# A change to a kernel

A Trainium2 kernel in raw Bass. Each change is traced through the code before it is run; then its result is given, and at the end why.

## The inputs

From the reference program:

~~~python
D_MODEL = 1024
BATCH = 1
SEQ = 512
DEPTH = 1
N_META = 16
MIX_WIDTH = D_MODEL
POOL_WIDTH = MIX_WIDTH // 2
POOL_WINDOWS = (2, 4, 8, 16)
N_POOL_GROUPS = 4
POOL_GROUP = POOL_WIDTH // N_POOL_GROUPS
GLA_HEADS = 4
GLA_VDIM = MIX_WIDTH - POOL_WIDTH
GLA_HEAD_V = GLA_VDIM // GLA_HEADS
GLA_KDIM = GLA_VDIM // 2
GLA_HEAD_K = GLA_KDIM // GLA_HEADS
GATE_RANK = 16
GATE_NORMALIZER = 16.0
CHUNK = 64
N_GROUPS = 4
EXPERTS_PER_GROUP = 4
N_EXPERTS = N_GROUPS * EXPERTS_PER_GROUP
TOP_K_IN_GROUP = 2
EXPERT_HIDDEN = D_MODEL // 4
EPS = 1e-6
IN_COLS = POOL_WIDTH + 2 * GLA_KDIM + 2 * GLA_VDIM + GATE_RANK
SPLIT_POINTS = (POOL_WIDTH,
                POOL_WIDTH + GLA_KDIM,
                POOL_WIDTH + 2 * GLA_KDIM,
                POOL_WIDTH + 2 * GLA_KDIM + GLA_VDIM,
                POOL_WIDTH + 2 * GLA_KDIM + 2 * GLA_VDIM)
DEPTH_2 = 2
HEAD_DIM = 64
N_HEADS_TOTAL = D_MODEL // HEAD_DIM
N_SB_HEADS = N_HEADS_TOTAL // 4
N_DIL_GROUPS = len(DIL_GROUPS)
def setup_inputs(seed=0):
    out = dict(first_inputs(seed))
    for name, value in second_inputs(seed + 1).items():
        if name != "x":
            out[name + "_2"] = value
    return out
def setup_inputs(seed=0):
    import zlib
    import numpy as np
    out = dict(_drawn_inputs(seed))
    spreads = {}
    factors = {'b_router_group': 4.066, 'b_router_expert': 6.707}
    for name, (base, spread) in spreads.items():
        noise = np.random.default_rng([zlib.crc32(name.encode()), seed]).standard_normal(out[name].shape)
        drawn = base * np.exp(spread * noise) if base else spread * noise
        out[name] = __import__('jax').numpy.asarray(drawn.astype(out[name].dtype))
    for name, factor in factors.items():
        out[name] = (out[name] * factor).astype(out[name].dtype)
    return out
~~~

## The kernel

This version passes the check below. Parts that the changes do not touch are left out, as marked.

~~~python
from contextlib import ExitStack
import numpy as np
import concourse.bass as bass
from concourse import mybir
F32 = mybir.dt.float32
F32R = mybir.dt.float32r
BF16 = mybir.dt.bfloat16
I32 = mybir.dt.int32
U32 = mybir.dt.uint32
ALU = mybir.AluOpType
ACT = mybir.ActivationFunctionType
AX = mybir.AxisListType.X
P = 128
T = 512
D = 1024
DC = D // P
TB = T // P
META = 16
L = META + T
POOL_WINDOWS = (2, 4, 8, 16)
GATE_RANK = 16
GLA_HEADS, GLA_K, GLA_V, CHUNK = 4, 64, 128, 64
N_CHUNK = T // CHUNK
N_GROUPS, PER_GROUP = 4, 4
N_EXPERTS = N_GROUPS * PER_GROUP
ROUTES = N_GROUPS + N_EXPERTS
TOP_K = 2
EXPERT_HIDDEN = D // 4
OVERFLOW = (T * TOP_K) // (P + 1)
TILES = N_EXPERTS + OVERFLOW
GU_PANELS = 4
TILE_PANELS = GU_PANELS + EXPERT_HIDDEN // P
EPS = 1e-6
DEPTH_2 = 2
HEAD = 64
SLOTS = 4
DILATIONS = (1, 4, 16)
WINDOWS = (128, 512, 2048)
ROPE_DIM = HEAD // 4
ROPE_THETA = 500000.0
D_FF = 2816
FF_GROUPS = (8, 8, 6)
MASKED = -1e30
RAW = 3
SPLIT = 3
AHEAD = 2
EARLY = 16
PANEL = DC * P
def matrix_panels(rows, cols, k_groups=None, width=P):
    out, r = [], 0
    for kc in k_groups or (rows // P,):
        for c in range(0, cols, width):
            out.append((r, kc * P, c, min(width, cols - c)))
        r += kc * P
    return out
# ... lines 56 to 71 left out
def ffn_order(gate, up, down, groups):
    out, j = [], 0
    for g, n in enumerate(groups):
        for i in range(n):
            out += [(gate, j), (up, j)]
            j += 1
        out += [(down, g * DC + m) for m in range(DC)]
    return out
def weight_order():
# ... lines 81 to 96 left out
    return o
class Engine:
    def __init__(self, sem):
        self.sem, self.count, self.ops, self.reached = sem, 0, [], {}
        self.last = None
    def wait(self, *marks):
        for m in marks:
            if m is None:
                continue
            if isinstance(m, list):
                self.wait(*m)
                continue
            sem, value = m
            if self.reached.get(id(sem), 0) < value:
                self.reached[id(sem)] = value
                self.ops.append(lambda e, s=sem, v=value: e.wait_ge(s, v))
    def run(self, make, *marks):
        self.wait(*marks)
        self.ops.append(make)
    def do(self, make, *marks):
        self.wait(*marks)
        self.count += 1
        self.ops.append(lambda e: make(e).then_inc(self.sem, 1))
        self.last = (self.sem, self.count)
        return self.last
    def only_if(self, condition, others):
        def emit(e):
            with e.If(condition(e)):
                for op in others.ops:
                    op(e)
        self.ops.append(emit)
def build(nc, dram, out):
    matrices, order = weight_matrices(), weight_order()
    stack = ExitStack()
    with stack:
        def sb(where, name, shape, dt=F32):
            return where.enter_context(nc.sbuf_tensor(name, shape, dt))
        def sem(name):
            return stack.enter_context(nc.semaphore(name))
        pe, act, dve, pool = (Engine(sem(f"{n}_done")) for n in ("pe", "act", "dve", "pool"))
        sync = Engine(sem("sync_unused"))
        bank_l = [stack.enter_context(nc.psum_tensor(f"bank_l{i}", [P, 512], F32)) for i in range(2)]
        bank_s = stack.enter_context(nc.psum_tensor("bank_s", [P, 3, 512], F32))
        bank_t = [stack.enter_context(nc.psum_tensor(f"bank_t{i}", [P, 512], F32)) for i in range(2)]
        bank_o = stack.enter_context(nc.psum_tensor("bank_o", [P, 512], F32))
        free_l, free_s, free_t, free_o = [[], []], [[], [], []], [[], []], [[]]
        x = sb(stack, "x", [P, DC, T])
        xg_hi = sb(stack, "xg_hi", [P, DC, L], F32R)
        xg_lo = sb(stack, "xg_lo", [P, DC, L], F32R)
        rstd = sb(stack, "rstd", [P, T])
        squares = sb(stack, "squares", [P, 2, T])
        square_sum = sb(stack, "square_sum", [P, T])
        w_raw = sb(stack, "w_raw", [P, RAW, PANEL])
        w_hi = sb(stack, "w_hi", [P, SPLIT, PANEL], F32R)
        w_lo = sb(stack, "w_lo", [P, SPLIT, PANEL], F32R)
        n_gain = 3 + 3 * DEPTH_2 + 1
        gains = sb(stack, "gains", [P, n_gain * DC])
        ident = sb(stack, "ident", [P, P])
        ident_bf = sb(stack, "ident_bf", [P, P], BF16)
        ones = sb(stack, "ones", [P, P])
        strict = sb(stack, "strict", [P, P])
        loads = {}
        def load(name, dst, src):
            s = sem(f"load_{name}")
            sync.ops.append(lambda e: e.dma_start(dst, src).then_inc(s, 16))
            loads[name] = (s, 16)
            return loads[name]
# ... lines 164 to 172 left out
        def gain(g, c):
            return gains[:, g * DC + c:g * DC + c + 1]
# ... lines 175 to 186 left out
        def panel_shape(i):
            name, j = order[i]
            r, rows, c, cols = matrices[name][j]
            return rows // P, cols
# ... lines 191 to 223 left out
        def split_ahead(i):
            while stream["split"] <= min(i + AHEAD, len(order) - 1):
                split_panel()
# ... lines 227 to 253 left out
        def next_l():
            turn["l"] ^= 1
            return turn["l"]
        def next_t():
            turn["t"] ^= 1
            return turn["t"]
# ... lines 260 to 265 left out
        def fence():
            marks = [e.last for e in (pe, act, dve, pool)]
            for e in (act, dve, pool):
                e.wait(*marks)
        def x_product(name, bank=None):
            b = next_l() if bank is None else bank
            kc, cols = panel_shape(stream["next"])
            done = product(name, lambda c: xg_hi[:, c, META:], lambda c: xg_lo[:, c, META:],
                           bank_l[b][0:cols, :], xg_ready, free_l[b])
            state["xg_used"] = done
            return b, done
# ... lines 277 to 290 left out
        def split_x(c, g, written):
            rounded = act.do(lambda e: e.activation(xg_hi[:, c, META:], x[:, c, :], ACT.Copy, scale=gain(g, c)),
                             written, state["xg_used"], xg_ready[c], loads["gains"])
            xg_ready[c] = dve.do(
                lambda e: e.scalar_tensor_tensor(xg_lo[:, c, META:], x[:, c, :], gain(g, c),
                                                 xg_hi[:, c, META:].bitcast(F32), ALU.mult, ALU.subtract),
                written, rounded, state["xg_used"], loads["gains"])
            x_read[c] = (x_read[c] or []) + [rounded, xg_ready[c]]
        def token_rstd():
            summed = pe.do(lambda e: e.matmul(bank_o[:, :], ones[:, :], square_sum[:, :],
                                              start=True, stop=True),
                           sum_mark[0], free_o[0], loads["ones"])
            state["sum_used"] = summed
            logged = act.do(lambda e: e.activation(rstd[:, :], bank_o[:, :], ACT.Ln,
                                                   scale=1.0 / D, bias=eps_col[:, 0:1]),
                            summed, dve.last, eps_ready)
            free_o[0] = logged
            state["rstd"] = act.do(lambda e: e.activation(rstd[:, :], rstd[:, :], ACT.Exp, scale=-0.5), logged)
        eps_col = sb(stack, "eps_col", [P, 1])
        eps_ready = dve.do(lambda e: e.memset(eps_col[:, :], EPS))
        def add_to_x(c, bank, done, factor, g=None, stats=True):
            written = dve.do(
                lambda e: e.scalar_tensor_tensor(x[:, c, :], bank_l[bank][:, :], factor, x[:, c, :],
                                                 ALU.mult, ALU.add),
                done, x_read[c], x_written[c])
            free_l[bank] = written
            x_written[c] = written
            x_read[c] = None
            if stats:
                add_square(c, written)
            if g is not None:
                split_x(c, g, written)
        def split_value(hi, lo, value, marks, free=None):
            rounded = act.do(lambda e: e.activation(hi, value, ACT.Copy), marks, free)
            return dve.do(lambda e: e.tensor_tensor(lo, value, hi.bitcast(F32), ALU.subtract), rounded, free)
# ... lines 326 to 369 left out
        def transpose_to(dst, src, n_out, n_in, t, at, marks):
            return pe.do(lambda e: e.transpose(bank_t[t][0:n_out, at:at + n_in], src, ident[0:n_in, 0:n_in]),
                         marks, loads["ident"])
        def mixer_1():
            with ExitStack() as phase:
# ... lines 375 to 382 left out
                resets = sb(phase, "resets", [P, L])
                gla_mask = sb(phase, "gla_mask", [P, T], I32)
                y_hi = sb(phase, "y1_hi", [P, DC, T], F32R)
                y_lo = sb(phase, "y1_lo", [P, DC, T], F32R)
# ... lines 387 to 532 left out
                    def scale_q(hp, b, done):
                        w = free_l[b] = dve.do(lambda e: e.scalar_tensor_tensor(
                            q_f[:, hp, :], bank_l[b][:, :], GLA_K ** -0.5, rstd[:, :], ALU.mult, ALU.mult),
                            done, state["rstd"])
                        qt_w.append(dve.do(lambda e: e.tensor_tensor(
                            q_f[:, hp, :], q_f[:, hp, :], la[:, hp, META:], ALU.mult), w, exps[hp][0]))
# ... lines 539 to 552 left out
                                ke_ready, v_w, free_s[s])
                        for hp in range(2):
                            src = bank_s[:, s, hp * P:(hp + 1) * P]
                            if n < 0:
                                carry_w[hp][0] = dve.do(lambda e, hp=hp, v=src: e.tensor_copy(
                                    carry[:, hp, 0, :], v), m)
                            else:
                                carry_w[hp][n + 1] = dve.do(lambda e, hp=hp, v=src: e.scalar_tensor_tensor(
                                    carry[:, hp, n + 1, :], carry[:, hp, n, :], decay[:, hp, n:n + 1], v,
                                    ALU.mult, ALU.add), m, carry_w[hp][n], decay_w[hp])
                            free_s[s] = carry_w[hp][n + 1]
                    for n in range(-1, 2):
                        carry_step(n)
                    to_q = x_product("q")
                    for n in range(2, 5):
                        carry_step(n)
                    scale_q(1, *to_q)
                    for n in range(5, N_CHUNK - 1):
                        carry_step(n)
                    zeroed = pool.do(lambda e: e.memset(scores[:, :, :], 0.0))
                    y_w = [None] * DC
                    scores_read = [None, None]
                    o_read, r_read, sq_read = [ke_ready, ke_ready], [kt_w, kt_w], la_w
                    u_read, p_read = None, None
                    def finish_head(h, o_w, o_sq, r_w):
                        z, t = h % 2, next_t()
                        m = pe.do(lambda e: e.matmul(bank_t[t][:, :], ones[:, :], o_square[:, :],
                                                     start=True, stop=True), o_sq, free_t[t])
                        a = act.do(lambda e: e.activation(head_rstd[:, :], bank_t[t][:, :], ACT.Ln,
                                                          scale=1.0 / GLA_V, bias=eps_col[:, 0:1]), m, marks["norm"])
                        free_t[t] = a
                        a = act.do(lambda e: e.activation(head_rstd[:, :], head_rstd[:, :], ACT.Exp, scale=-0.5), a)
                        v = dve.do(lambda e: e.scalar_tensor_tensor(
                            o_f[:, z, :], o_f[:, z, :], vecs[:, 6:7], head_rstd[:, :], ALU.mult, ALU.mult), a, o_w)
                        marks["norm"] = v
                        v = dve.do(lambda e: e.tensor_tensor(o_f[:, z, :], o_f[:, z, :], r_f[:, z, :], ALU.mult),
                                   v, r_w)
                        r_read[z] = v
                        y_w[4 + h] = o_read[z] = split_value(y_hi[:, 4 + h, :], y_lo[:, 4 + h, :], o_f[:, z, :], v)
                        return m
                    marks = {"norm": v_w}
                    pending = None
                    for h in range(GLA_HEADS):
                        hp, po, z = h // 2, 64 * (h % 2), h % 2
                        u_w = both("pool", pool_u[:, :], dst_free=u_read)
                        width, src, cur, flip = 1, pool_u[:, :], u_w, 0
                        while width < POOL_WINDOWS[h]:
                            dst = pool_s[:, flip, :]
                            cur = (pool if width < 4 else dve).do(lambda e, d=dst, s=src, w=width: e.tensor_tensor(
                                d[:, 2 * w - 1:L], s[:, 2 * w - 1:L], s[:, w - 1:L - w], ALU.add),
                                cur, p_read, zeroed)
                            src, width, flip = dst, 2 * width, flip ^ 1
                        dst = pool_s[:, flip, META:L]
                        pooled = dve.do(lambda e, d=dst, s=src, h=h: e.scalar_tensor_tensor(
                            d, s[:, META:L], 1.0 / POOL_WINDOWS[h], pool_u[:, META:L], ALU.mult, ALU.subtract),
                            cur, u_w)
                        t = next_t()
                        for blk in range(TB):
                            m = pe.do(lambda e, a=blk * P, b=(blk + 1) * P, hp=hp, po=po, t=t: e.matmul(
                                bank_t[t][:, a:b], k_f[po:po + 64, hp, META + a:META + b],
                                q_f[po:po + 64, hp, a:b], start=True, stop=True),
                                kt_w[hp], qt_w[hp], free_t[t])
                        scores_w = free_t[t] = dve.do(lambda e, z=z, t=t: e.copy_predicated(
                            scores[:, z, :], gla_mask[:, :], bank_t[t][:, :]),
                            m, zeroed, scores_read[z], loads["gla_mask"])
                        if pending:
                            sq_read = finish_head(*pending)
                        b, done = x_product("r")
                        r_w = free_l[b] = dve.do(lambda e, b=b, z=z: e.tensor_tensor(
                            r_f[:, z, :], bank_l[b][:, :], rstd[:, :], ALU.mult), done, state["rstd"], r_read[z])
                        r_w = act.do(lambda e, z=z: e.activation(r_f[:, z, :], r_f[:, z, :], ACT.Silu), r_w)
                        b = next_l()
                        m = pe.do(lambda e, b=b, d=dst, h=h: e.matmul(bank_l[b][:, :], pool_w[:, h, :], d,
                                                                      start=True, stop=True),
                                  pooled, free_l[b], loads["pool_w"])
                        u_read, p_read = pooled, m
                        sc = vecs[:, 2 + h:3 + h]
                        hi = act.do(lambda e, b=b, h=h, s=sc: e.activation(y_hi[:, h, :], bank_l[b][:, :],
                                                                           ACT.Copy, scale=s), m, loads["vecs"])
                        y_w[h] = free_l[b] = dve.do(lambda e, b=b, h=h, s=sc: e.scalar_tensor_tensor(
                            y_lo[:, h, :], bank_l[b][:, :], s, y_hi[:, h, :].bitcast(F32),
                            ALU.mult, ALU.subtract), hi)
                        for blk in range(TB):
                            pe.run(lambda e, blk=blk, h=h, z=z: e.matmul(
                                bank_o[:, blk * P:(blk + 1) * P], v_tok[:, blk, h * P:(h + 1) * P],
                                scores[:, z, blk * P:(blk + 1) * P], start=(blk == 0), stop=False,
                                skip_group_check=True), scores_w, free_o[0], v_w)
                        for n in range(N_CHUNK):
                            m = pe.do(lambda e, n=n, hp=hp, po=po: e.matmul(
                                bank_o[:, n * CHUNK:(n + 1) * CHUNK], carry[po:po + 64, hp, n, :],
                                q_f[po:po + 64, hp, n * CHUNK:(n + 1) * CHUNK], start=False,
                                stop=(n == N_CHUNK - 1), skip_group_check=True), carry_w[hp][n])
                        scores_read[z] = m
                        o_w = act.do(lambda e, z=z: e.activation(o_f[:, z, :], bank_o[:, :], ACT.Copy), m, o_read[z])
                        o_sq = free_o[0] = act.do(lambda e: e.activation(o_square[:, :], bank_o[:, :], ACT.Square),
                                                  m, sq_read)
                        pending = (h, o_w, o_sq, r_w)
                    finish_head(*pending)
                for m in range(DC):
                    b = next_l()
                    done = product("out", lambda c: y_hi[:, c, :], lambda c: y_lo[:, c, :],
                                   bank_l[b][:, :], y_w, free_l[b])
                    add_to_x(m, b, done, 1.0, 1)
                token_rstd()
        router_bias = sb(stack, "router_bias", [ROUTES, 1])
        load("router_bias", router_bias[:, :], dram["router_bias"])
        x_rows = nc.dram_tensor("x_rows", (T, D), F32, kind="Internal").ap()
        slot_token = nc.dram_tensor("slot_token", (TILES * P, 1), U32, kind="Internal").ap()
        y_rows = nc.dram_tensor("y_rows", (TILES * P, D), F32, kind="Internal").ap()
        load("slot_zeros", slot_token, dram["slot_zeros"])
        def mixture():
            fence()
            with ExitStack() as phase:
                table = sb(phase, "overflow_expert", [1, 8], I32)
                slot_of = sb(phase, "slot_of", [P, TB, TOP_K], U32)
                token_of = sb(phase, "token_of", [P, TILES], U32)
                weight = sb(phase, "weight", [P, TOP_K, TB, 1])
                early_stack = ExitStack()
                w_early = sb(early_stack, "w_early", [P, EARLY, PANEL])
                with ExitStack() as routing:
                    lt = sb(routing, "logits_t", [P, T])
                    xn = sb(routing, "xn", [P, DC, T])
                    rows = sb(routing, "rows", [P, 2, D])
                    lg = sb(routing, "logits", [P, TB, ROUTES])
                    rank = sb(routing, "rank", [P, TB, 4])
                    hot_g = sb(routing, "hot_g", [P, TB, 4])
                    hot = [sb(routing, f"hot{i}", [P, TB, 4]) for i in range(TOP_K)]
                    tmp4 = sb(routing, "tmp4", [P, TB, 4])
                    tmp16 = sb(routing, "tmp16", [P, TB, 4, 4])
                    el = sb(routing, "el", [P, TB, 4])
                    pick = sb(routing, "pick", [P, TB, 4])
                    col = sb(routing, "col", [P, 8, TB, 1])
                    chosen = [sb(routing, f"chosen{i}", [P, TB, N_EXPERTS]) for i in range(TOP_K)]
                    both_c = sb(routing, "both_chosen", [P, TB, N_EXPERTS])
                    slots = sb(routing, "slots", [P, TB, N_EXPERTS])
                    tile_n = sb(routing, "tile_n", [P, 3, N_EXPERTS])
                    numbers = sb(routing, "numbers", [1, OVERFLOW, N_EXPERTS])
                    upto = sb(routing, "upto", [1, OVERFLOW, N_EXPERTS])
                    owner = sb(routing, "owner", [1, OVERFLOW])
                    first_slot = sb(routing, "first_slot", [P, N_EXPERTS])
                    behind = sb(routing, "behind", [P, TB, N_EXPERTS])
                    slot_f = sb(routing, "slot_f", [P, TOP_K, TB, 1])
                    token_id = sb(routing, "token_id", [P, TB], U32)
                    ones16 = sb(routing, "ones16", [P, N_EXPERTS])
                    sync.wait(*[e.last for e in (pe, act, dve, pool)])
                    load("rank", rank[:, :, :], dram["rank"])
                    load("numbers", numbers[:, :, :], dram["numbers"])
                    load("token_id", token_id[:, :], dram["token_id"])
                    load("first_slot", first_slot[:, :], dram["first_slot"])
                    for k, i in enumerate(early_panels):
                        early[i] = (w_early[:, k, :],
                                    load(f"early{k}", w_early[:, k, :], dram["experts"][order[i][1]]))
                    xn_w = []
                    for c in range(DC):
                        xn_w.append(dve.do(lambda e, c=c: e.scalar_tensor_tensor(
                            xn[:, c, :], x[:, c, :], gain(1, c), rstd[:, :], ALU.mult, ALU.mult),
                            state["rstd"], x_written[c]))
                        x_read[c] = (x_read[c] or []) + [xn_w[c]]
                    b_route, done = x_product("route")
                    stored_rows = sem("rows_stored")
                    row_sems = [sem("row_written0"), sem("row_written1")]
                    for blk in range(TB):
                        z = blk % 2
                        marks = []
                        for h in range(2):
                            t = next_t()
                            for c in range(4):
                                m = pe.do(lambda e, t=t, c=c, h=h, blk=blk: e.transpose(
                                    bank_t[t][:, c * P:(c + 1) * P], xn[:, 4 * h + c, blk * P:(blk + 1) * P],
                                    ident[:, :]), xn_w[4 * h + c], free_t[t])
                            marks.append(act.do(lambda e, t=t, h=h, z=z: e.activation(
                                rows[:, z, h * 512:(h + 1) * 512], bank_t[t][:, :], ACT.Copy), m,
                                (row_sems[z], 16) if blk >= 2 else None))
                            free_t[t] = marks[-1]
                        sync.wait(*marks)
                        sync.ops.append(lambda e, blk=blk, z=z: e.dma_start(
                            x_rows[blk * P:(blk + 1) * P, :], rows[:, z, :]).then_inc(row_sems[z], 16))
                    m = free_l[b_route] = dve.do(lambda e: e.tensor_tensor(
                        lt[0:ROUTES, :], bank_l[b_route][0:ROUTES, :], rstd[0:ROUTES, :], ALU.mult),
                        done, state["rstd"])
                    m = dve.do(lambda e: e.tensor_scalar(lt[0:ROUTES, :], lt[0:ROUTES, :], router_bias[:, 0:1],
                                                         None, ALU.add), m, loads["router_bias"])
                    t_logits = next_t()
                    for blk in range(TB):
                        p = pe.do(lambda e, blk=blk: e.transpose(bank_t[t_logits][:, blk * 32:blk * 32 + ROUTES],
                                                                 lt[0:ROUTES, blk * P:(blk + 1) * P],
                                                                 ident[0:ROUTES, 0:ROUTES]), m, free_t[t_logits])
                    m = free_t[t_logits] = dve.do(lambda e: e.tensor_copy(
                        lg[:, :, :], bank_t[t_logits][:, 0:TB * 32].rearrange("p (b r) -> p b r", r=32)[:, :, 0:ROUTES]), p)
                    def chain(make, *marks):
                        return dve.do(make, dve.last, *marks)
                    def wide(v):
                        return v.to_broadcast([P, TB, 4])
                    def first_of(values, peak, dst):
                        chain(lambda e: e.tensor_tensor(tmp4[:, :, :], values, wide(peak), ALU.is_equal))
                        chain(lambda e: e.tensor_tensor(tmp4[:, :, :], tmp4[:, :, :], rank[:, :, :], ALU.mult),
                              loads["rank"])
                        chain(lambda e: e.tensor_reduce(col[:, 7, :, :], tmp4[:, :, :], AX, ALU.max))
                        chain(lambda e: e.tensor_tensor(dst, tmp4[:, :, :], wide(col[:, 7, :, :]), ALU.is_equal))
                    g_l = lg[:, :, 0:N_GROUPS]
                    chain(lambda e: e.tensor_reduce(col[:, 0, :, :], g_l, AX, ALU.max))
                    first_of(g_l, col[:, 0, :, :], hot_g[:, :, :])
                    m = chain(lambda e: e.tensor_tensor(pick[:, :, :], g_l, wide(col[:, 0, :, :]), ALU.subtract))
                    exp_g = act.do(lambda e: e.activation(pick[:, :, :], pick[:, :, :], ACT.Exp), m)
                    e_l = lg[:, :, N_GROUPS:].rearrange("p b (g e) -> p b g e", e=4)
                    def by_group(v):
                        return v.rearrange("p b (g o) -> p b g o", o=1).to_broadcast([P, TB, 4, 4])
                    def by_expert(v):
                        return v.rearrange("p b (o e) -> p b o e", o=1).to_broadcast([P, TB, 4, 4])
                    chain(lambda e: e.tensor_tensor(tmp16[:, :, :, :], e_l, by_group(hot_g[:, :, :]), ALU.mult))
                    chain(lambda e: e.tensor_reduce(el[:, :, :], tmp16[:, :, :, :].rearrange("p b g e -> p b e g"),
                                                    AX, ALU.add))
                    chain(lambda e: e.tensor_reduce(col[:, 2, :, :], el[:, :, :], AX, ALU.max))
                    first_of(el[:, :, :], col[:, 2, :, :], hot[0][:, :, :])
                    chain(lambda e: e.tensor_reduce(col[:, 1, :, :], pick[:, :, :], AX, ALU.add), exp_g)
                    m = chain(lambda e: e.tensor_tensor(pick[:, :, :], el[:, :, :], wide(col[:, 2, :, :]),
                                                        ALU.subtract))
                    exp_e = act.do(lambda e: e.activation(pick[:, :, :], pick[:, :, :], ACT.Exp), m)
                    chain(lambda e: e.scalar_tensor_tensor(el[:, :, :], hot[0][:, :, :], -3e38, el[:, :, :],
                                                           ALU.mult, ALU.add))
                    chain(lambda e: e.tensor_reduce(col[:, 3, :, :], el[:, :, :], AX, ALU.max))
                    first_of(el[:, :, :], col[:, 3, :, :], hot[1][:, :, :])
                    for i in range(TOP_K):
                        chain(lambda e, i=i: e.tensor_tensor(
# ... lines 777 to 807 left out
                    chain(lambda e: e.tensor_tensor(
                        upto[:, :, :], numbers[:, :, :],
                        tile_n[0:1, 1:2, :].to_broadcast([1, OVERFLOW, N_EXPERTS]), ALU.is_ge), loads["numbers"])
                    chain(lambda e: e.tensor_reduce(owner[:, :], upto[:, :, :], AX, ALU.add))
                    chain(lambda e: e.tensor_scalar(
                        table[:, 0:OVERFLOW], owner[:, :], float(N_EXPERTS - 1), None, ALU.min))
                    table_w = chain(lambda e: e.tensor_copy(table[:, OVERFLOW:OVERFLOW + 1],
                                                            tile_n[0:1, 1, N_EXPERTS - 1:N_EXPERTS]))
                    chain(lambda e: e.tensor_tensor(tile_n[:, 2, :], tile_n[:, 1, :], tile_n[:, 0, :], ALU.subtract))
# ... lines 817 to 851 left out
                def stream_panel(products, *marks):
                    i = stream["next"]
                    assert order[i][0] == "experts"
                    stream["next"] += 1
                    split_ahead(i)
                    slot = i % SPLIT
                    pe.wait(split_ready[i], *marks)
                    slot_used[slot] = panel_products(pe, products, w_hi[:, slot, :], w_lo[:, slot, :])
                    return slot_used[slot]
                def panel_products(tensor, products, hi_w, lo_w):
                    for dst, hi, lo, at, first, last in products:
                        for n, (lhs, w) in enumerate(((hi, hi_w), (hi, lo_w), (lo, hi_w))):
                            op = (lambda e, d=dst, a=lhs, v=w[:, at:at + 512], f=first and n == 0,
                                  z=last and n == 2: e.matmul(d, a, v, start=f, stop=z))
                            done = tensor.do(op) if n == 2 else tensor.run(op)
                    return done
                def run_tiles(tag, engines, banks, first_tile, tiles, tile_panel):
# ... lines 869 to 884 left out
                    def split(hi, lo, value, marks, free):
                        rounded = act.do(lambda e: e.activation(hi, value, ACT.Copy), marks, free)
                        return dve.do(lambda e: e.tensor_tensor(lo, value, hi.bitcast(F32), ALU.subtract),
                                      rounded, free)
                    def gather(i):
                        z = i % 2
                        pool.wait(slot_read[z])
                        at = first_tile + i
                        pool.ops.append(lambda e: e.indirect_dma_start(
                            out=x_slot[:, z, :], out_offset=None, in_=x_rows,
                            in_offset=bass.IndirectOffsetOnAxis(ap=token_of[:, at:at + 1], axis=0)
                        ).then_inc(gathered[z], 16))
# ... lines 897 to 909 left out
                    def gate_up(i, j, b):
                        z = i % 2
                        return tile_panel([(bank_l[b][:, :], xt_hi[:, z, c, :], xt_lo[:, z, c, :],
                                            512 * (c % 2), c == 0, c == DC - 1) for c in (2 * j, 2 * j + 1)],
                                          xt_w[z], free_l[b])
                    def transpose_hidden(i):
                        z = i % 2
                        for c in range(2):
                            m = pe.do(lambda e, c=c: e.transpose(bank_s[:, 2, c * P:(c + 1) * P],
                                                                 hidden[:, z, c * P:(c + 1) * P], ident[:, :]),
                                      hidden_w[z], free_s[2])
                        ht_w[z] = free_s[2] = split(ht_hi[:, z, :, :], ht_lo[:, z, :, :],
                                                    bank_s[:, 2, 0:2 * P].rearrange("p (c s) -> p c s", s=P),
                                                    m, ht_read[z])
                        hidden_read[z] = m
                    def down(i):
                        z = i % 2
                        for c in range(2):
                            done = tile_panel([(bank_s[:, h, :], ht_hi[:, z, c, :], ht_lo[:, z, c, :], 512 * h,
                                                c == 0, c == 1) for h in range(2)], ht_w[z], free_s[0], free_s[1])
                        ht_read[z] = done
                        stored_before = (y_stored[z], 16 * (i // 2)) if i >= 2 else None
                        free_s[0] = act.do(lambda e: e.activation(y_slot[:, z, 0:512], bank_s[:, 0, :], ACT.Copy),
                                           done, stored_before)
                        free_s[1] = dve.do(lambda e: e.tensor_copy(y_slot[:, z, 512:], bank_s[:, 1, :]),
                                           done, stored_before)
                        pool.wait(free_s[0], free_s[1])
                        at = (first_tile + i) * P
                        pool.ops.append(lambda e: e.dma_start(y_rows[at:at + P, :],
                                                              y_slot[:, z, :]).then_inc(y_stored[z], 16))
                    gather(0)
                    gather(1)
                    transpose_tokens(0)
                    for i in range(tiles + 1):
                        z = i % 2
                        if i < tiles:
                            b = next_l()
                            gate_up(i, 0, b)
                        if i:
                            transpose_hidden(i - 1)
                        if i < tiles:
                            gate_up(i, 1, b)
                            if i + 1 < tiles:
                                transpose_tokens(i + 1)
                            if i + 2 < tiles:
                                gather(i + 2)
                            gate_up(i, 2, b)
                            done = gate_up(i, 3, b)
                            xt_read[z] = done
                            g = act.do(lambda e, z=z, b=b: e.activation(act_g[:, z, :], bank_l[b][:, 0:hid],
                                                                        ACT.Silu), done, act_read[z])
                            hidden_w[z] = free_l[b] = act_read[z] = dve.do(lambda e, z=z, b=b: e.tensor_tensor(
                                hidden[:, z, :], bank_l[b][:, hid:], act_g[:, z, :], ALU.mult), g, hidden_read[z])
                        if i:
                            down(i - 1)
                    return [(y_stored[0], 16 * ((tiles + 1) // 2)), (y_stored[1], 16 * (tiles // 2))]
                with ExitStack() as stage:
                    y_all_stored = run_tiles("tile", (pe, act, dve, pool), (free_l, free_s, free_t),
                                             0, N_EXPERTS, stream_panel)
                early_stack.close()
                before = [e.last for e in (pe, act, dve, pool)] + y_all_stored
                mains = (pe, act, dve, pool, sync)
                subs = [Engine(sem(f"overflow_{n}")) for n in ("pe", "act", "dve", "pool", "sync")]
                for sub in subs:
                    sub.wait(before)
                with ExitStack() as stage:
                    o_raw = sb(stage, "o_raw", [P, 2, PANEL])
                    o_hi = sb(stage, "o_hi", [P, 2, PANEL], F32R)
                    o_lo = sb(stage, "o_lo", [P, 2, PANEL], F32R)
                    o_arrived = [sem("overflow_arrived0"), sem("overflow_arrived1")]
                    o_order = []
                    for i in range(OVERFLOW + 1):
                        o_order += [(i, j) for j in range(GU_PANELS) if i < OVERFLOW]
                        o_order += [(i - 1, j) for j in range(GU_PANELS, TILE_PANELS) if i]
                    o_state = {"n": 0, "ready": [], "used": [None, None]}
                    o_registers = {}
                    s_pe, s_act, s_dve, s_pool, s_sync = subs
                    def overflow_load(k):
                        tile, part = o_order[k]
                        r = k % 2
                        def dma(e):
                            if tile not in o_registers:
                                o_registers[tile] = e.value_load(table[0:1, tile:tile + 1], min_val=0,
                                                                 max_val=N_EXPERTS - 1)
                            return e.dma_start(o_raw[:, r, :], dram["experts"][
                                bass.ds(o_registers[tile], 1), part, :, :].rearrange("o p w -> (o p) w")
                            ).then_inc(o_arrived[r], 16)
                        if k >= 2:
                            s_sync.wait(o_state["ready"][k - 2])
                        s_sync.ops.append(dma)
                        arrived = (o_arrived[r], 16 * (k // 2 + 1))
                        rounded = s_act.do(lambda e: e.activation(o_hi[:, r, :], o_raw[:, r, :], ACT.Copy),
                                           arrived, o_state["used"][r])
                        o_state["ready"].append(s_dve.do(lambda e: e.tensor_tensor(
                            o_lo[:, r, :], o_raw[:, r, :], o_hi[:, r, :].bitcast(F32), ALU.subtract),
                            arrived, rounded, o_state["used"][r]))
                    def overflow_panel(products, *marks):
                        k = o_state["n"]
                        o_state["n"] += 1
                        while len(o_state["ready"]) <= min(k + 1, len(o_order) - 1):
                            overflow_load(len(o_state["ready"]))
                        s_pe.wait(o_state["ready"][k], *marks)
                        o_state["used"][k % 2] = panel_products(s_pe, products, o_hi[:, k % 2, :], o_lo[:, k % 2, :])
                        return o_state["used"][k % 2]
                    overflow_stored = run_tiles("overflow", subs[:4], ([None] * 2, [None] * 3, [None] * 2),
                                                N_EXPERTS, OVERFLOW, overflow_panel)
                    after = [sub.last for sub in subs[:4]] + overflow_stored
                    for sub in subs:
                        sub.wait([m for m in after if m])
                def overflow_tiles(e):
                    return e.value_load(table[0:1, OVERFLOW:OVERFLOW + 1], min_val=0, max_val=OVERFLOW)
                for main, sub in zip(mains, subs):
                    main.wait(table_w)
                    main.only_if(lambda e: overflow_tiles(e) > 0, sub)
                y_pair = sb(phase, "y_pair", [P, 2, TOP_K, D])
                fetched = [sem(f"y_fetched{i}") for i in range(2)]
                pair_read = [None, None]
                pool.wait(y_all_stored)
                pool.wait(*[e.last for e in (pe, act, dve)])
                sources = [(Engine(None), y_rows, lambda e: overflow_tiles(e) > 0),
                           (Engine(None), y_rows[0:N_EXPERTS * P, :], lambda e: overflow_tiles(e) == 0)]
                for blk in range(TB):
                    z = blk % 2
                    for fetch, y_source, _ in sources:
                        fetch.wait(pair_read[z])
                        for i in range(TOP_K):
                            fetch.ops.append(lambda e, blk=blk, i=i, z=z, source=y_source: e.indirect_dma_start(
                                out=y_pair[:, z, i, :], out_offset=None, in_=source,
                                in_offset=bass.IndirectOffsetOnAxis(ap=slot_of[:, blk, i:i + 1], axis=0)
                            ).then_inc(fetched[z], 16))
                    m = dve.do(lambda e, blk=blk, z=z: e.tensor_scalar(
                        y_pair[:, z, 0, :], y_pair[:, z, 0, :], weight[:, 0, blk, :], None, ALU.mult),
                        (fetched[z], 16 * TOP_K * (blk // 2 + 1)), weight_w)
                    m = dve.do(lambda e, blk=blk, z=z: e.scalar_tensor_tensor(
                        y_pair[:, z, 0, :], y_pair[:, z, 1, :], weight[:, 1, blk, :], y_pair[:, z, 0, :],
                        ALU.mult, ALU.add), m)
                    for h in range(2):
                        t = next_t()
                        for c in range(4):
                            p = pe.do(lambda e, t=t, c=c, h=h, z=z: e.transpose(
                                bank_t[t][:, c * P:(c + 1) * P], y_pair[:, z, 0, (4 * h + c) * P:(4 * h + c + 1) * P],
                                ident[:, :]), m, free_t[t])
                        cs = slice(4 * h, 4 * h + 4)
                        w = free_t[t] = dve.do(lambda e, t=t, cs=cs, blk=blk: e.tensor_tensor(
                            x[:, cs, blk * P:(blk + 1) * P], x[:, cs, blk * P:(blk + 1) * P],
                            bank_t[t][:, :].rearrange("p (c s) -> p c s", s=P), ALU.add),
                            p, x_read[cs], x_written[cs])
                        if blk == TB - 1:
                            for c in range(4 * h, 4 * h + 4):
                                x_written[c], x_read[c] = w, None
                                add_square(c, w)
                    pair_read[z] = p
                for fetch, _, condition in sources:
                    pool.only_if(condition, fetch)
                token_rstd()
        def normalise(g, g_next=None, store=False):
            for c in range(DC):
                w = x_written[c] = dve.do(lambda e, c=c: e.scalar_tensor_tensor(
                    x[:, c, :], x[:, c, :], gain(g, c), rstd[:, :], ALU.mult, ALU.mult),
                    state["rstd"], x_read[c], x_written[c])
                x_read[c] = None
                if store:
                    sync.wait(w)
                    sync.ops.append(lambda e, c=c: e.dma_start(out[:, c, :], x[:, c, :]).then_inc(stored, 16))
                else:
                    add_square(c, w)
                    split_x(c, g_next, w)
            if not store:
                token_rstd()
        stored = sem("stored")
        rotate = sb(stack, "rotate", [P, P])
        suffix = sb(stack, "suffix", [P, P])
        minus = sb(stack, "minus", [P, P])
        masks_f = sb(stack, "masks_bf", [P, 2 * P + 4 * P + 4 * P + P], BF16)
        load("rotate", rotate[:, :], dram["rotate"])
        load("suffix", suffix[:, :], dram["suffix"])
        load("minus", minus[:, :], dram["minus"])
        load("masks", masks_f[:, :], dram["masks"])
        MASK_END = (2 * P, 6 * P, 10 * P)
        def mixer_2(l):
            g_out = 3 + 3 * l + 2
            name = f"in_{l}"
            fence()
            with ExitStack() as phase:
                o_f = sb(phase, f"o_f_{l}", [P, 4, T])
                gates = sb(phase, f"gates_{l}", [P, 16, T])
                att = ExitStack()
                qk = sb(att, f"qk_{l}", [P, 16, T])
                v_tok = sb(att, f"vt_{l}", [P, TB, D])
                rope = ExitStack()
                cos = sb(rope, f"cos_{l}", [P, T])
                sin = sb(rope, f"sin_{l}", [P, T])
                rot = sb(rope, f"rot_{l}", [P, 2, T])
                val = sb(rope, f"values_{l}", [P, 2, T])
                sync.wait(*[e.last for e in (pe, act, dve, pool)])
                load(f"cos_{l}", cos[:, :], dram["cos"])
                load(f"sin_{l}", sin[:, :], dram["sin"])
                rot_read = [None, None]
                qk_w = [None] * 16
                pending = {"do": None}
                def next_panel():
                    b, done = x_product(name)
                    if pending["do"]:
                        pending["do"]()
                    pending["do"] = None
                    return b, done
                def rotated_panel(i):
                    b, done = next_panel()
                    scale = HEAD ** -0.5 if i < 6 else 1.0
                    w = free_l[b] = dve.do(lambda e: e.scalar_tensor_tensor(
                        qk[:, i, :], bank_l[b][:, :], scale, rstd[:, :], ALU.mult, ALU.mult), done, state["rstd"])
                    def rest():
                        t, r = next_t(), i % 2
                        m = pe.do(lambda e: e.matmul(bank_t[t][:, :], rotate[:, :], qk[:, i, :],
                                                     start=True, stop=True), w, free_t[t], loads["rotate"])
                        free_t[t] = dve.do(lambda e: e.tensor_tensor(
                            rot[:, r, :], bank_t[t][:, :], sin[:, :], ALU.mult), m, rot_read[r], loads[f"sin_{l}"])
                        a = pool.do(lambda e: e.tensor_tensor(qk[:, i, :], qk[:, i, :], cos[:, :], ALU.mult),
                                    w, m, loads[f"cos_{l}"])
                        qk_w[i] = rot_read[r] = pool.do(lambda e: e.tensor_tensor(
                            qk[:, i, :], qk[:, i, :], rot[:, r, :], ALU.add), a, free_t[t])
                    pending["do"] = rest
                v_w = []
                def value_panel(i):
                    b, done = next_panel()
                    r = i % 2
                    w = free_l[b] = dve.do(lambda e: e.tensor_tensor(val[:, r, :], bank_l[b][:, :],
                                                                     rstd[:, :], ALU.mult),
                                           done, state["rstd"], val_read[r])
                    def rest():
                        t = next_t()
                        for blk in range(TB):
                            m = pe.do(lambda e, blk=blk: e.transpose(
                                bank_t[t][:, blk * P:(blk + 1) * P], val[:, r, blk * P:(blk + 1) * P], ident[:, :]),
                                w, free_t[t])
                        val_read[r] = m
                        free_t[t] = act.do(lambda e: e.activation(
                            v_tok[:, :, i * P:(i + 1) * P], bank_t[t][:, :].rearrange("p (b c) -> p b c", c=P),
                            ACT.Copy), m)
                        v_w.append(free_t[t])
# ... lines 1150 to 1173 left out
                def gate_panel():
                    i = gate_n["i"]
                    if i == 16:
                        return
                    gate_n["i"] += 1
                    b, done = x_product(name)
                    free_l[b] = gate_w[i] = dve.do(lambda e: e.tensor_tensor(
                        gates[:, i, :], bank_l[b][:, :], rstd[:, :], ALU.mult), done)
# ... lines 1182 to 1237 left out
                        def rest(g=g, k0=k0, nb=nb, y=y, w=w):
                            head = (g * SLOTS + s) * HEAD
                            for j in range(nb):
                                m2 = pe.do(lambda e, j=j: e.matmul(
                                    bank_o[po:po + 64, 0:P], v_tok[:, k0 + j, head:head + HEAD],
                                    prob_t[:, y, j * P:(j + 1) * P], start=(g == 1 and j == 0),
                                    stop=(g == 0 and j == nb - 1)), w, v_w, free_o[0])
                            pt_read[y] = m2
                            if g == 0:
                                free_o[0] = dve.do(lambda e: e.tensor_copy(
                                    o_f[po:po + 64, s // 2, blk * P:(blk + 1) * P], bank_o[po:po + 64, 0:P]), m2)
                                o_w.append(free_o[0])
# ... lines 1250 to 1311 left out
                def stick_values(h, weights):
                    z, po = h % 2, 64 * (h % 2)
                    for kb in range(TB):
                        f, w = flat[kb], T - kb * P
                        m = pe.do(lambda e, kb=kb, f=f, w=w: e.matmul(
                            bank_o[po:po + 64, kb * P:T], v_tok[:, kb, 768 + h * HEAD:768 + (h + 1) * HEAD],
                            prob[:, z, f:f + w], start=(kb == 0), stop=(kb == TB - 1),
                            skip_group_check=True), weights, free_o[0], v_w)
                    prob_read[z] = m
                    free_o[0] = dve.do(lambda e: e.tensor_copy(o_f[po:po + 64, 2 + h // 2, :],
                                                               bank_o[po:po + 64, :]), m)
                    o_w.append(free_o[0])
# ... lines 1324 to 1342 left out
                def split_y(m, w):
                    y_w[m] = part_read[m % 2] = split_value(y_hi[:, m, :], y_lo[:, m, :], part[:, m % 2, 0, :], w)
# ... lines 1345 to 1378 left out
        sync.wait((stored, 16 * DC))
        block = stack.enter_context(nc.Block())
        def body(engine):
            def emit(e):
                for op in engine.ops:
                    op(e)
            return emit
# ... lines 1386 to 1390 left out
def constants():
# ... lines 1392 to 1415 left out
    gla_mask = np.tile((same & (i[:, None] <= i[None, :])).astype(np.int32), (1, TB))
    return {
# ... lines 1418 to 1424 left out
        "token_id": (np.arange(TB)[None, :] * P + i[:, None]).astype(np.uint32),
        "numbers": np.broadcast_to(np.arange(OVERFLOW, dtype=np.float32)[None, :, None],
                                   (1, OVERFLOW, N_EXPERTS)).copy(),
        "first_slot": np.broadcast_to(np.arange(N_EXPERTS, dtype=np.float32) * P, (P, N_EXPERTS)).copy(),
        "rank": np.broadcast_to(np.arange(4, 0, -1, dtype=np.float32), (P, TB, 4)).copy(),
    }
def kernel(**a):
# ... lines 1432 to 1435 left out
    def chunks(v):
        return v.reshape(-1, P).T
    def feature_major(v):
        return np.ascontiguousarray(v.T.reshape(DC, P, -1).transpose(1, 0, 2))
    def padded(w):
        return np.pad(w, ((0, 0), (0, P - w.shape[1])))
# ... lines 1442 to 1482 left out
    dram = {n: nc.dram_tensor(f"in_{n}", v.shape, mybir.dt.from_np(v.dtype), kind="ExternalInput").ap()
            for n, v in arrays.items()}
    out = nc.dram_tensor("out_t", (P, DC, T), F32, kind="ExternalOutput").ap()
# ... lines 1486 to 1490 left out
~~~

## The check

Each version is built for the chip and then run in the instruction-level simulator with its race detector on. The run must end, and the outputs must be finite and agree with the reference within bounds. A version can fail by a data race, a semaphore race, a deadlock, NaN or inf, wrong values, a read of memory that it has not written, or a refusal by the build. The simulator fills memory that was never written with NaN and refuses most reads of bytes that still belong to an earlier tile.

## Change 1, to the kernel above

~~~diff
--- before.py
+++ after.py
@@ -1020,14 +1020,14 @@
                     return e.value_load(table[0:1, OVERFLOW:OVERFLOW + 1], min_val=0, max_val=OVERFLOW)
                 for main, sub in zip(mains, subs):
                     main.wait(table_w)
-                    main.only_if(lambda e: overflow_tiles(e) > 0, sub)
+                    main.only_if(lambda e: overflow_tiles(e) >= 0, sub)
                 y_pair = sb(phase, "y_pair", [P, 2, TOP_K, D])
                 fetched = [sem(f"y_fetched{i}") for i in range(2)]
                 pair_read = [None, None]
                 pool.wait(y_all_stored)
                 pool.wait(*[e.last for e in (pe, act, dve)])
-                sources = [(Engine(None), y_rows, lambda e: overflow_tiles(e) > 0),
-                           (Engine(None), y_rows[0:N_EXPERTS * P, :], lambda e: overflow_tiles(e) == 0)]
+                sources = [(Engine(None), y_rows, lambda e: overflow_tiles(e) >= 0),
+                           (Engine(None), y_rows[0:N_EXPERTS * P, :], lambda e: overflow_tiles(e) < 0)]
                 for blk in range(TB):
                     z = blk % 2
                     for fetch, y_source, _ in sources:
~~~

### Trace

1. The diff, hunk by hunk.
   - `main.only_if(lambda e: overflow_tiles(e) > 0, sub)` becomes `>= 0`, for five queues. It guards the overflow tiles: `o_raw`, `o_hi`, `o_lo`, the PSUM banks, `x_rows` reads, `y_rows` rows from 2048, and the semaphores of `subs`.
   - The first entry of `sources` gets `>= 0`. It guards the fetch from all of `y_rows` into `y_pair`, on `fetched[z]`.
   - The second entry gets `< 0` in place of `== 0`. It guards the fetch from `y_rows[0:N_EXPERTS * P, :]`.

2. Values. OVERFLOW is (512*2)//129 = 7, and TILES = 23. `value_load(..., min_val=0, max_val=OVERFLOW)` reads `table[0:1, 7:8]`, the integer copy of the last entry of `tile_n[0:1, 1, :]`, declared to lie in 0 to 7. For 1 to 7 the old and new conditions agree: overflow runs, source 0 runs, source 1 does not. Only count 0 alters the executed path: the overflow tiles now run, and source 0 replaces source 1. Zero is neither negative as signed nor as unsigned, so the two new conditions remain complementary.

3. Can five queues disagree? Each queue evaluates the same word after `main.wait(table_w)`. All five enter at any count. The waits among `s_pe`, `s_act`, `s_dve`, `s_pool` and `s_sync` then meet increments made inside the same bodies. A split decision does not arise.

4. Does a forced overflow body have valid expert indices at count 0? `upto` is `numbers >= tile_n[0:1, 1:2, :]`, reduced into `owner`, then `ALU.min` with 15 into `table[:, 0:7]`. If the last cumulative entry is 0, the cumulative entries before it are 0, so tile 0 compares true 16 times, giving owner 16 clamped to 15. The middle tile 3 and last tile 6 give the same. The load from `dram["experts"]` with `max_val=N_EXPERTS - 1` stays inside the array. The cumulative arithmetic is partly left out, but the clamp is printed. For count 2, tiles 2 to 6 already take this same clamp.

5. Does the gather read a valid row for an unused tile? `in_offset` takes `token_of[:, at:at + 1]`, at = 16, 19, 22. `token_of` has 23 columns, and `slot_token` of 23*128 rows is loaded by `slot_zeros`. The scatter and load into `token_of` are left out. The names and sizes printed cover all 23 tiles, and an unfilled slot points to row 0 of `x_rows`, which is written. A filler row of finite data gives a finite result that no `slot_of` names.

6. Overflow loads by hand: `o_order` has 7*6 = 42 entries. k=0 uses slot 0 and waits for 16; k=1 slot 1, 16; k=20 slot 0, 16*11 = 176; k=41 slot 1, 16*21 = 336. Each k >= 2 waits `ready[k - 2]`, so one DMA is in flight on each semaphore. This meets the Trainium skill's rule that only a full 16 per DMA tells landing.

7. Does the memory ordering hold when entered? Every sub begins with `sub.wait(before)`, which holds the last mark of each engine and `y_all_stored`; that covers banks and the closed early storage. At the end each sub waits `after`, including `overflow_stored`: with 7 tiles, 16*4 = 64 and 16*3 = 48. The stores number four on z=0 (i=0,2,4,6) and three on z=1. Thus `y_pair`, allocated after `stage` closes, is touched only after the overflow body finishes.

8. Does source 0 read an unwritten part of `y_rows`? Rows 0 to 2047 are stored by the main tiles, rows 2048 to 2943 by tiles 16 to 22 at `(first_tile + i) * P`. All are awaited in `s_pool` before the fetch bodies on the same queue. So the full view is written at every count, and at 0 it now is only because step 3's condition also changed. The two edits fit together.

9. Fetch counts: only source 0 increments. blk 0 and 1 give `fetched` 32 each; blk 2 and 3 give 64. The consumer waits `16 * TOP_K * (blk // 2 + 1)`, 32 then 64. The second fetch of a slot waits `pair_read[z]`. Neither double increments nor a missing 32 occur. Source 1's untaken body is harmless at run time.

10. A remaining question is whether the builder accepts comparisons whose result the bounds fix. The comparison still takes a loaded runtime value, and the Trainium skill does not say otherwise; the printed lines show no refusal.

11. Weighing: the riskiest new access is source 0's full `y_rows` read at count 0, closed by the tile stores to row 2943 and the `overflow_stored` wait. Extra work is spent, but the values remain. The forecast is a pass, with constant comparison handling as the small remaining risk.

Verdict before the run: it passes the check (chance of passing: 90 in 100).

### Result

The version failed with a data race.

~~~text
RaceCondition: Single-core race (core 0)
WRITE(hid_hi_ff1_0) without proper synchronization with prior op READ(overflow_expert) which is Pool_sequencer instruction #166, but this WRITE is only synchronized with Pool_sequencer instructions through #164.
Prior Instruction I-4979 :  PL TensorLoad out=[R[Pool_tmp_load_overflow_expert_4978]] in=[dt.int32@overflow_expert_set+7:[[8, 1], [1, 1]]] 
Current Instruction I-2518 : ACT Activation wait:S[dve_done]>=452 out=[dt.float32r@hid_hi_ff1_0_set:[[4096, 128], [1, 512]]] in=[dt.float32@val_ff1_0_set:[[1024, 128], [1, 512]], 0, 1, 0] func=ActivationFunctionType.Copy  update:S[act_done]++1
~~~

## Trying a fix

The earlier read is Pool #166, a TensorLoad of word 7 of `overflow_expert`: `table[0:1, OVERFLOW:OVERFLOW + 1]`, read by `overflow_tiles`. The writer is ACT, waiting for `dve_done` 452, known ordered only after Pool through #164. `table` belongs to `phase`; `hid_hi_ff1_0` likely reuses its bytes. `pool.only_if` loads the word for each source. At count 0 the old order was load, skip, load, fetches, so DVE's wait on `fetched` covered both loads. With `>= 0` on source 0 and `< 0` on source 1 it is load, fetches, load, skip; no increment follows. `fence` cannot help: `pool.last` names an earlier `do`. The repair needs a counted Pool increment after the last load. Putting the taken source last supplies it with the existing fetches, adding no semaphore.

~~~diff
--- before.py
+++ after.py
@@ -1027,6 +1027,6 @@
                 pool.wait(y_all_stored)
                 pool.wait(*[e.last for e in (pe, act, dve)])
-                sources = [(Engine(None), y_rows, lambda e: overflow_tiles(e) >= 0),
-                           (Engine(None), y_rows[0:N_EXPERTS * P, :], lambda e: overflow_tiles(e) < 0)]
+                sources = [(Engine(None), y_rows[0:N_EXPERTS * P, :], lambda e: overflow_tiles(e) < 0),
+                           (Engine(None), y_rows, lambda e: overflow_tiles(e) >= 0)]
                 for blk in range(TB):
                     z = blk % 2
~~~

Both condition loads now precede the eight fetches on Pool, whose full counts of 32 and 64 DVE awaits before writing `x`; later ACT work that follows DVE is thereby ordered after the loads, as in the passing kernel at count 0. Counts, bytes and conditions stay as they are. The overflow body had already run without a report, and its closing waits cover later reuse. A second fault hidden behind this report is the remaining risk, and a small one. Chance of passing: 93 in 100.

The patched version passed the check.

The run confirms that placing the taken source last closes the race; the patched version was not run on a chip. The patch cures the fault and gives up no part of the change. "no increment follows" holds only up to `mixer_2`: `pool.do` in `mixer_2` increments later. "The repair needs a counted Pool increment" is too strong: keeping `table` allocated past the later write would leave no reused bytes to race over. The lines that allocate `hid_hi_ff1_0` and those that call the phases are left out; that it shares bytes with `overflow_expert` follows from the message, which pairs the two.

## Why change 1 failed

The deciding rule, from the message and the code, is that a write to reused bytes must be ordered after the earlier read, a register load included. Before the change, the fetches behind the last load covered both loads at count 0.

A chip is exposed too: the Trainium skill's overview calls unsynchronised access a real hazard between independent engines. If ACT overtook the load, Pool would branch on other data. Such an overtaking was not run.

The trace in hindsight. Step 9 went wrong with "Source 1's untaken body is harmless at run time." The body is untaken, but its condition is still evaluated. Step 2 names the bodies that change but not that the fetches now come before the second load; step 7 checked reuse for `y_pair` and never for `table`. Step 11 took the read of `y_rows` for the riskiest access and so passed over that load.

The printed `table = sb(phase, ...)`, the loop `for fetch, _, condition in sources`, and `only_if`, which adds no increment, showed it: listing, per count, which signal follows each load leaves one condition without any in `mixture`.

The same listing shows that the original conditions leave source 1's load uncovered for any count above 0, so the kernel before the change passed only because its input gives count 0; at a higher count its path is the one that failed here, which was not run on that kernel. The patched version has its taken source last at every count. Steps 3 and 8 and the fetch counts of step 9 hold. Step 5's claim that unfilled slots hold row 0 rests on the name `slot_zeros`.

To carry over. When a branch condition changes, find for every register load in a condition the later signal that orders it before its bytes are reused; a skipped body takes away its signals, and they may be the only ones that covered the load of its own condition.
